# A change to a kernel

A Trainium2 kernel in Tile for eight cores. Each change is traced through the code before it is run; then its result is given, and at the end why.

## The inputs

From the reference program:

~~~python
D_MODEL = 2048
BATCH = 1
SEQ = 256
DEPTH = 1
CHUNK = 64
NORM_EPS = 1e-6
GDN_HEADS = 8
GDN_HEAD_DIM = 128
GDN_WIDTH = GDN_HEADS * GDN_HEAD_DIM
GDN_CONV = 4
ATT_HEADS = 8
ATT_HEAD_DIM = 128
ATT_WIDTH = ATT_HEADS * ATT_HEAD_DIM
ATT_LEFT_CHUNKS = 8
BAND = (ATT_LEFT_CHUNKS + 1) * CHUNK
REL_MAX = 256
REL_SIZE = REL_MAX + CHUNK
D_FF = 5504
IN_SPLIT = (GDN_WIDTH, GDN_WIDTH, GDN_WIDTH, GDN_WIDTH, GDN_HEADS, GDN_HEADS,
            ATT_WIDTH, ATT_WIDTH, ATT_WIDTH, D_MODEL, D_MODEL)
IN_WIDTH = sum(IN_SPLIT)
kernel_name = "hybrid_gdn_chunkattn_macaron_block"
_drawn_inputs = setup_float32
def setup_float32(seed: int = 0) -> dict:
    key = jax.random.key(0)
    ks = jax.random.split(key, 24)
    f32 = jnp.float32
    L = DEPTH
    nrm = lambda k, shape, fan_in: jax.random.normal(k, shape, f32) * (fan_in ** -0.5)
    gain = lambda k, shape: 1.0 + 0.02 * jax.random.normal(k, shape, f32)
    dt = jnp.exp(jax.random.uniform(ks[8], (L, GDN_HEADS), f32, math.log(1e-3), math.log(1e-1)))
    return {
        "x": jax.random.normal(ks[0], (BATCH, SEQ, D_MODEL), f32),
        "ffn1_norm": gain(ks[1], (L, D_MODEL)),
        "ffn1_w_gate": nrm(ks[2], (L, D_MODEL, D_FF), D_MODEL),
        "ffn1_w_up": nrm(ks[3], (L, D_MODEL, D_FF), D_MODEL),
        "ffn1_w_down": nrm(ks[4], (L, D_FF, D_MODEL), D_FF),
        "mix_norm": gain(ks[5], (L, D_MODEL)),
        "w_in": nrm(ks[6], (L, D_MODEL, IN_WIDTH), D_MODEL),
        "gdn_conv": nrm(ks[7], (L, GDN_CONV, 3 * GDN_WIDTH), GDN_CONV),
        "gdn_A_log": jnp.log(jax.random.uniform(ks[9], (L, GDN_HEADS), f32, 1.0, 16.0)),
        "gdn_dt_bias": dt + jnp.log(-jnp.expm1(-dt)),
        "gdn_out_norm": gain(ks[10], (L, GDN_HEAD_DIM)),
        "att_q_norm": gain(ks[11], (L, ATT_HEAD_DIM)),
        "att_k_norm": gain(ks[12], (L, ATT_HEAD_DIM)),
        "att_rel_bias": 0.1 * jax.random.normal(ks[13], (L, ATT_HEADS, REL_SIZE), f32),
        "w_branch_gdn": nrm(ks[14], (L, GDN_WIDTH, D_MODEL), GDN_WIDTH),
        "w_branch_att": nrm(ks[15], (L, ATT_WIDTH, D_MODEL), ATT_WIDTH),
        "w_out": nrm(ks[16], (L, D_MODEL, D_MODEL), D_MODEL),
        "ffn2_norm": gain(ks[17], (L, D_MODEL)),
        "ffn2_w_gate": nrm(ks[18], (L, D_MODEL, D_FF), D_MODEL),
        "ffn2_w_up": nrm(ks[19], (L, D_MODEL, D_FF), D_MODEL),
        "ffn2_w_down": nrm(ks[20], (L, D_FF, D_MODEL), D_FF),
    }
def setup_float32(seed=0):
    import zlib
    import numpy as np
    out = dict(_drawn_inputs(seed))
    spreads = {}
    factors = {'ffn1_norm': 5.903,
     'mix_norm': 5.132,
     'gdn_out_norm': 8.0,
     'att_q_norm': 8.0,
     'att_k_norm': 8.0,
     'att_rel_bias': 29.238,
     'ffn2_norm': 22.304}
    for name, (base, spread) in spreads.items():
        noise = np.random.default_rng([zlib.crc32(name.encode()), seed]).standard_normal(out[name].shape)
        drawn = base * np.exp(spread * noise) if base else spread * noise
        out[name] = __import__('jax').numpy.asarray(drawn.astype(out[name].dtype))
    for name, factor in factors.items():
        out[name] = (out[name] * factor).astype(out[name].dtype)
    return out
def setup_inputs():
    return {k: jnp.asarray(v).astype(jnp.bfloat16) for k, v in setup_float32(0).items()}
~~~

## The kernel

This version passes the check below. Parts that the changes do not touch are left out, as marked.

~~~python
import ml_dtypes
import numpy as np
import concourse.bass as bass
from concourse import mybir
F32 = mybir.dt.float32
BF = mybir.dt.bfloat16
H16 = mybir.dt.float16
ACT = mybir.ActivationFunctionType
OP = mybir.AluOpType
AX = mybir.AxisListType
ALL = ("core_a", "core_b", "hbm")
T = 256
EPS = 1e-6
NF = 5
TAIL = 48
def input_shard_spec():
    col = (None, None, ALL)
    return {
        "ffn1_w_gate": col, "ffn1_w_up": col, "ffn1_w_down": col,
        "ffn2_w_gate": col, "ffn2_w_up": col, "ffn2_w_down": col,
        "w_branch_gdn": col, "w_branch_att": col, "w_out": col,
        "mix_norm": (None, ALL), "ffn2_norm": (None, ALL),
        "gdn_A_log": (None, ALL), "gdn_dt_bias": (None, ALL),
        "att_rel_bias": (None, ALL, None),
    }
def _tables():
    sel = np.zeros((8, 128, 2), np.float32)
    for p in range(8):
        for r in range(8):
            sel[p, r * 16 + p, 0] = 1
            sel[p, r * 16 + 8 + p, 1] = 1
    return sel
def kernel(tc, ins, outs):
    nc = tc.nc
    PE, DVE, SC, GP, SP = nc.tensor, nc.vector, nc.scalar, nc.gpsimd, nc.sync
    G = [list(range(8))]
# ... lines 37 to 41 left out
    with contextlib.ExitStack() as es:
        sb = es.enter_context(tc.sbuf_pool(name="sb", bufs=1))
        ps = es.enter_context(tc.psum_pool(name="ps", bufs=1))
        def S(shape, dt, name, tag=None, bufs=None):
            kw = {}
            if tag:
                kw["tag"] = tag
            if bufs:
                kw["bufs"] = bufs
            return sb.tile(shape, dt, name=name, **kw)
        cnt = [0]
        def acc():
            cnt[0] += 1
            return ps.tile([128, 2, T], F32, name=f"acc{cnt[0]}", tag="acc", bufs=4)
        def misc(shape=(128, 512), dt=F32):
            cnt[0] += 1
            return ps.tile(list(shape), dt, name=f"misc{cnt[0]}", tag="misc", bufs=3)
        def att(shape=(128, 512), dt=F32):
            cnt[0] += 1
            return ps.tile(list(shape), dt, name=f"att{cnt[0]}", tag="att", bufs=1)
        C = {"order": True}
        def pe(i):
            if C["order"]:
                dep(i, C.get("pe"), False)
                C["pe"] = i
            return i
        def mm(o, l, r, start, stop):
            return pe(PE.matmul(o, l, r, start=start, stop=stop))
        def mma(o, l, r, start, stop):
            return pe(PE.matmul(o, l, r, start=start, stop=stop, skip_group_check=True))
        def tr(o, i, ident):
            return pe(PE.transpose(o, i, ident))
        def dep(ins, on, sync=True):
            if on is not None:
                tc.add_manual_dep(ins.ins, on.ins.name, mybir.DependencyInfo(
                    mybir.DependencyClass.Sync if sync else mybir.DependencyClass.NoSync,
                    mybir.DependencyReason.DATA), reason="order")
        flight = []
        def load(dst, src, kb, on=None, window=2048, **kw):
            i = SP.dma_start(out=dst, in_=src, **kw)
            dep(i, on)
            tot = kb
            for j_, k_ in reversed(flight):
                if tot + k_ > window:
                    dep(i, j_)
                    break
                tot += k_
            flight.append((i, kb))
            return i
# ... lines 91 to 94 left out
        def load_x(q):
            SP.dma_start(out=xtt[:, :, q * 512:(q + 1) * 512],
                         in_=ins["x"][0, :, q * 512:(q + 1) * 512].rearrange("(t p) c -> p t c", p=128))
        load_x(0)
        SP.dma_start(out=n1r[:], in_=ins["ffn1_norm"][0, :].rearrange("(k p) -> k p", p=128))
        MC = [(0, 384), (384, 304)]
        def load_gu(pre, i, nm, on=None, split=4, window=2048):
            o, n = MC[i]
            w = S([128, 16, n], BF, f"{pre}{nm}{i}", tag=f"w{nm}{i}")
            k = 16 // split
            parts = []
            for q in range(split):
                parts.append(lambda on=on, q=q: load(w[:, q * k:(q + 1) * k, :], ins[f"{pre}_w_{nm}"][0, q * k * 128:(q + 1) * k * 128, o:o + n]
                                              .rearrange("(k p) c -> p k c", p=128), 4 * n // split, on, window))
            return w, parts
        def issue(parts):
            for f in parts:
                f()
        def load_d(pre, p, on=None, window=2048):
            v = ins[f"{pre}_w_down"][0].rearrange("(r f) c -> f r c", r=8)
            if p < NF:
                w = S([128, 8, 256], BF, f"{pre}dn{p}", tag=f"wdn{p}")
                load(w[:], v[p * 128:p * 128 + 128], 512, on, window)
                return w
            w = S([128, 3, 256], BF, f"{pre}dn{p}", tag=f"wdn{p}")
            vt = ins[f"{pre}_w_down"][0].rearrange("(r f) c -> r f c", r=8)
            for b in range(3):
                load(w[:, b, :], vt[:, 640 + b * 16:656 + b * 16, :], 64, on, window)
            return w
        K = {}
        def consts():
# ... lines 126 to 135 left out
            SP.dma_start(out=wab[:], in_=ins["w_in"][0][bass.ds(pid * 256, 256), 4096:4112].rearrange("(k p) c -> p k c", p=128))
            K.update(xo=xo, cwr=cwr, wab=wab)
        def consts_late():
            sel = S([128, 2], BF, "sel")
# ... lines 140 to 150 left out
            SP.dma_start(out=Hb[:], in_=bass.AP(rel, 64, [[1, 128], [1, 128]]))
            K.update(sel=sel, alog=alog, dtb=dtb, Ha=Ha, Hb=Hb)
        wg1, wu1 = [], []
        for i in range(2):
# ... lines 155 to 165 left out
        win = ins["w_in"][0]
        segs = {"gq": 0, "gk": 1024, "gv": 2048, "gz": 3072, "aq": 4112, "ak": 5136, "av": 6160}
        wi = {}
        xo = K["xo"]
        def load_seg(n, on=None, half=None):
            if n not in wi:
                if n == "av":
                    pr = S([128, 2, 16, 128], BF, "wi_vz", tag="wi_vz")
                    wi["av"], wi["gz"] = pr[:, 0], pr[:, 1]
                else:
                    wi[n] = S([128, 16, 128], BF, "wi_" + n, tag="wi_" + n)
            ks = slice(0, 16) if half is None else slice(half * 4, half * 4 + 4)
            load(wi[n][:, ks, :], win[ks.start * 128:ks.stop * 128, bass.ds(pid * 128 + segs[n], 128)]
                 .rearrange("(k p) c -> p k c", p=128), 1024 if half is None else 256, on)
        def load_gate(n, o, parts=1):
            w = S([128, 16, 256], BF, "wi_" + n)
            m = 16 // parts
            for q in range(parts):
                load(w[:, q * m:(q + 1) * m, :], win[q * m * 128:(q + 1) * m * 128, bass.ds(pid * 256 + o, 256)]
                     .rearrange("(k p) c -> p k c", p=128), 1024 // parts)
            wi[n] = w
        wbr = {}
        def load_br(n, on=None):
            if not wbr:
                C["wbr"] = S([128, 2, 8, 256], BF, "wbr", tag="wup1")
            w = C["wbr"][:, len(wbr)]
            load(w, ins["w_branch_" + n][0].rearrange("(h p) c -> p h c", p=128), 512, on)
            wbr[n] = w
        idb = S([128, 128], BF, "idb")
        GP.memset(idb[:], 1.0)
        GP.affine_select(out=idb[:], in_=idb[:], pattern=[[-1, 128]], compare_op=OP.is_equal, fill=0.0, base=0,
                         channel_multiplier=1)
        idf_t = S([128, 128], F32, "idf")
# ... lines 199 to 211 left out
        def split(hi, lo, src):
            DVE.tensor_copy(out=hi, in_=src)
            return DVE.tensor_tensor(out=lo, in0=src, in1=hi, op=OP.subtract)
        LN = lambda o, i, scale=1.0: sact(out=o, in_=i, func=ACT.Ln, bias=epsc[:], scale=scale)
        def rs(o, i, scale, tmp):
            LN(tmp, i, scale)
            return sact(out=o, in_=tmp, func=ACT.Exp, scale=-0.5)
        def sigmoid(v, src):
            sact(out=v, in_=src, func=ACT.Exp, scale=-1.0)
            sact(out=v, in_=v, func=ACT.Ln, bias=onesf[:, 0:1])
            sact(out=v, in_=v, func=ACT.Exp, scale=-1.0)
        tab = {"pre": None}
        def table(name, after=None):
            i = SC.preload_act_table_set(name)
            dep(i, after, False)
            tab["pre"] = i
        def sact(**kw):
            i = SC.activation(**kw)
            dep(i, tab["pre"], False)
            return i
        tn = ["L128", "L64", "U64", "L32", "U32", "Ld", "Ud", "caus", "J"]
        masks = S([128, len(tn), 128], BF, "masks")
        M = {n: masks[:, i, :] for i, n in enumerate(tn)}
        def make_masks():
            def asel(v, pattern, op, base, cm):
                GP.affine_select(out=v, in_=v, pattern=pattern, compare_op=op, fill=0.0, base=base, channel_multiplier=cm)
            GP.memset(masks[:, 0:5, :], 0.0)
            GP.memset(masks[:, 5:9, :], 1.0)
# ... lines 240 to 292 left out
        def x_sq(q):
            for t in range(2):
                i = sact(out=junk[:], in_=xtt[:, t, q * 512:(q + 1) * 512], func=ACT.Square, accum_out=ssq4[:, t, q:q + 1])
                dep(i, C.get("eva"), False)
                C["eva"] = i
        def x_stats():
            ssq0 = S([128, 2], F32, "ssq0")
            DVE.tensor_reduce(out=ssq0[:], in_=ssq4[:], axis=AX.X, op=OP.add)
            tm0 = S([128, 2], F32, "tm0")
            last_exp = rs(rs0[:], ssq0[:], 1.0 / 2048, tm0[:])
            split(rsh[:, 0], rsh[:, 1], rs0[:])
            table("silu_and_others", last_exp)
        def x_bcast():
            p = misc()
            for t in range(2):
                for s in range(2):
                    mma(p[:, t * 128:(t + 1) * 128], rsh[:, s, t:t + 1].to_broadcast([128, 128]), idb[:],
                        t == 0 and s == 0, s == 1)
            DVE.tensor_copy(out=rbc1[:], in_=p[:, 0:256])
        def ffn_up(pre, wg, wu, rhs_of, halves, rbc, cc, recvs, acts, after=None, mid=None):
            banks, started = {}, set()
            for gi_, ms in enumerate(((0, 1, 2), (3, 4, 5))):
# ... lines 315 to 376 left out
                for m in ms:
# ... lines 378 to 383 left out
                    DVE.tensor_tensor(out=g[:], in0=gp, in1=rbc[0:n], op=OP.mult)
                    C["silu"] = sact(out=g[:], in_=g[:], func=ACT.Silu)
                    DVE.tensor_tensor(out=u[:], in0=up, in1=rb, op=OP.mult)
                    C["evd"] = fin_ = DVE.tensor_tensor(out=a[:], in0=g[:], in1=u[:], op=OP.mult)
# ... lines 388 to 393 left out
        def act_tiles(pre):
            return [S([128, 8 if m < 5 else 3, T], BF, f"{pre}act{m}", tag=f"act{m}") for m in range(6)]
# ... lines 396 to 401 left out
        def coll(shared, n):
            with tc.collective(replica_groups=G, shared_outs=[s_[:] for s_ in shared], sems=n) as cc:
                C["cc"], C["s"] = cc, list(cc.sems)
                yield cc
        cs = es.enter_context(contextlib.ExitStack())
        def open_coll(shared, n):
            cs.close()
            return cs.enter_context(coll(shared, n))
        def send(dst, src, pat="R p f -> S p R f"):
            s = C["s"].pop()
            d = dst if isinstance(dst, bass.AP) else dst[:]
            inc = C["cc"].remote_dma_broadcast_einops(d, src if isinstance(src, bass.AP) else src[:], remote_sem=s, repeat=pat)
            C["cc"].wait_inc(s, inc, acquire=[d])
        wg2, wu2, wd2 = [None] * 2, [None] * 2, [None] * 6
        if True:
            cc = open_coll(acts1 + [x1t, st1, abg], 10)
            recvs = [C["s"].pop() for _ in range(6)]
            def after1(m, on):
                if m >= 3:
                    wd1[m] = load_d("ffn1", m, on, 2048)
                if m == 5:
                    load_seg("gk")
            x_part(0)
            ffn_up("f1", wg1, wu1, lambda kt, h: hT[:, kt, :], [None], rbc1, cc, recvs, acts1, after1)
            consts_late()
            load_seg("gq", None, 0)
            sel, alog, dtb, cwr, Ha, Hb, wab = [K[n] for n in ("sel", "alog", "dtb", "cwr", "Ha", "Hb", "wab")]
            table("natural_log_exp_and_others", C["silu"])
            pn = misc((128, 7), BF)
            tr(pn[:], nrow[:], idb[0:7, 0:7])
# ... lines 432 to 442 left out
            tr(pcw[:], cwr[:], idb[0:12, 0:12])
            DVE.tensor_copy(out=cwf[:].rearrange("p s k -> p (s k)"), in_=pcw[:])
            yb = [acc(), acc()]
            for p, j in ((0, 0), (0, 1), (1, 0), (1, 1), (2, 0), (2, 1), (3, 0), (3, 1), (4, 0), (5, 0), (4, 1), (5, 1)):
                for r in range(8 if p < 5 else 3):
                    mma(yb[j][:, 0, :], wd1[p][:, r, j * 128:(j + 1) * 128], acts1[p][:, r, :],
                        p == 0 and r == 0, p == 5 and r == 2)
            dgt = S([128, 2048], BF, "dgt", tag="wdn0")
            dg = dgt[:].rearrange("p (a b) -> p a b", b=128)
            for s in range(3):
                for k in range(4):
                    DVE.tensor_scalar(out=dg[:, s * 4 + k, :], in0=idb[:], scalar1=cwf[:, s, k:k + 1], scalar2=None, op0=OP.mult)
            def keep_warm(n):
                p = att()
                for _ in range(n):
                    mm(p[:, 0:256], onesb[:], masks[:, 0:2, :], start=True, stop=True)
            def residual_send(pre, yb, coef, base, normf, xall, st, with_ab=None, after=None):
                xT = base
                wc = S([128, 2], F32, pre + "wc")
                DVE.tensor_scalar(out=wc[:], in0=normf, scalar1=coef, scalar2=None, op0=OP.mult)
                xw = [S([128, T], F32, pre + f"xw{j}", tag="ffg", bufs=2) for j in range(2)]
                for j in range(2):
                    DVE.tensor_scalar(out=xw[j][:], in0=base[:, j, :], scalar1=normf[:, j:j + 1], scalar2=None,
                                      op0=OP.mult)
                pay = [S([128, T], BF, pre + f"pay{j}", tag=f"pay{j}") for j in range(2)]
                sq = S([128, 2, T], BF, pre + "sq", tag="sq")
                sp_ps = misc()
                if with_ab is not None:
                    ab_ps = misc()
                for j in range(2):
                    pi = DVE.scalar_tensor_tensor(out=pay[j][:], in0=yb[j][:, 0, :], scalar=wc[:, j:j + 1],
                                                  in1=xw[j][:], op0=OP.mult, op1=OP.add)
                    send(xall[j], pay[j])
                    if j == 1:
                        for i in (1, 2):
                            load_seg("gq", pi, i)
                    DVE.scalar_tensor_tensor(out=xT[:, j, :], in0=yb[j][:, 0, :], scalar=coef, in1=base[:, j, :],
                                             op0=OP.mult, op1=OP.add)
                    sact(out=sq[:, j, :], in_=xT[:, j, :], func=ACT.Square)
                    if j == 1:
                        keep_warm(3)
                    mma(sp_ps[:, 0:256], onesb[:], sq[:, j, :], j == 0, j == 1)
                    if with_ab is not None:
                        mma(ab_ps[0:16, 0:256], with_ab[:, j, :], pay[j][:], j == 0, j == 1)
                ss = S([1, 2, T], BF, pre + "ss", tag="ss")
                split(ss[:, 0], ss[:, 1], sp_ps[0:1, 0:256])
                send(st, ss, "R p h f -> S (R h p) f")
                if with_ab is not None:
                    abp = S([16, 2, T], BF, pre + "abp")
                    pi = split(abp[:, 0], abp[:, 1], ab_ps[0:16, 0:256])
                    send(abg, abp, "R p h f -> S (R p) h f")
                between()
                if after:
                    after(1, pi)
                return xT
            def stats(st, rbc, on):
                p = misc()
                dep(mm(p[:, 0:256], onesb[0:16, :], st, start=True, stop=True), on, False)
                C["exp"] = rs(rbc, p[:, 0:256], 1.0 / 2048, rbc)
            def stats_col(pre, st):
                p = misc()
                for t in range(2):
                    mm(p[:, t:t + 1], st[:, t * 128:(t + 1) * 128], onesb[0:16, 0:1], start=True, stop=True)
                tm = S([128, 2], F32, pre + "tm")
                rc = S([128, 2], F32, pre + "rc")
                rs(rc[:], p[:, 0:2], 1.0 / 2048, tm[:])
                return rc
            def after_x1(j, on):
                load_seg("gq", on, 3)
                load_gate("ga", 9232, 4)
                load_seg("gv")
                load_seg("aq")
            bA = acc()
            def between():
                for r in range(8):
                    mma(bA[:, 0, :], wi["gk"][:, 2 * r, :], x1all[0][:, r, :], r == 0, False)
            x1T = residual_send("x1", yb, 0.5, xoT, nmixf, x1all, st1, wab, after_x1)
            for n in ("ak", "av", "gz"):
                load_seg(n)
            load_gate("gg", 7184)
            wo = S([128, 16, 256], BF, "wo")
            load_br("att")
            load_br("gdn")
            load(wo[:], ins["w_out"][0].rearrange("(k p) c -> p k c", p=128), 1024)
            g0, g0p = load_gu("ffn2", 0, "gate", None, 4, 2048)
            u0, u0p = load_gu("ffn2", 0, "up", None, 4, 2048)
            wg2[0], wu2[0] = g0, u0
            opened = set()
            H = [slice(0, 128), slice(128, 256)]
            def first(bank):
                st = bank.name not in opened
                opened.add(bank.name)
                return st
            def proj(bank, h, w, j, rs_=range(8)):
                for r in rs_:
                    mma(bank[:, h, :], w[:, 2 * r + j, :], x1all[j][:, r, :], first(bank), j == 1 and r == 7)
            def projv(bank, h, w, j, t):
                for r in range(8):
                    mma(bank[:, h, H[t]], x1all[j][:, r, H[t]], w[:, 2 * r + j, :], first(bank), j == 1 and r == 7)
            units, done = [], set()
            def unit(name, size, fn):
                units.append((name, size, fn))
            def fill(n):
                while n > 0 and units:
                    name, size, fn = units.pop(0)
                    fn()
                    done.add(name)
                    n -= size
            def need(name):
                while name not in done:
                    assert units, name
                    fill(1)
            B = {}
            def bank(n):
                if n not in B:
                    B[n] = acc()
                return B[n]
            def proj_units(n, bn, h):
                for j in range(2):
                    for x in range(2):
                        unit(f"{n}{j}{x}", 4, lambda j=j, x=x: proj(bank(bn), h, wi[n], j, range(4 * x, 4 * x + 4)))
            AR = {}
            dsz = {F32: 4, BF: 2, H16: 2}
            def arena(name, tag, nbytes):
                AR[name] = [S([128, nbytes // 2], BF, "ar_" + name, tag=tag), 0, nbytes]
            def V(name, dt, *shape):
                if name not in AR:
                    arena(name, "wi_" + name, 4096)
                t_, o, cap = AR[name]
                n = int(np.prod(shape))
                nb = n * dsz[dt]
                assert o + nb <= cap, (name, o, nb, cap)
                AR[name][1] = o + nb
                v = t_[:, o // 2:(o + nb) // 2]
                if dt is not BF:
                    v = v.bitcast(dt)
                if len(shape) == 2:
                    v = v.rearrange("p (a b) -> p a b", b=shape[1])
                elif len(shape) == 3:
                    v = v.rearrange("p (a b c) -> p a b c", b=shape[1], c=shape[2])
                return v
            T_ = {}
            def att_norm():
                aqk = V("gq", F32, 2, 256)
                DVE.tensor_tensor(out=aqk, in0=B["C"][:], in1=rbc2[:].unsqueeze(1).to_broadcast([128, 2, T]), op=OP.mult)
                asq = V("gv", BF, 512)
                sact(out=asq, in_=aqk.rearrange("p s t -> p (s t)"), func=ACT.Square)
                T_.update(aqk=aqk, asq=asq)
            def att_norm2():
                p = att()
                mm(p[:], onesb[:], T_["asq"], start=True, stop=True)
                arn = V("gq", F32, 2, 256)
                arnf = arn.rearrange("p s t -> p (s t)")
                rs(arnf, p[:], 1.0 / 128, arnf)
                wqf = S([128, 2], F32, "wqf")
                DVE.tensor_scalar(out=wqf[:, 0:1], in0=nf[:, 4:5], scalar1=float(128 ** -0.5), scalar2=None, op0=OP.mult)
                DVE.tensor_copy(out=wqf[:, 1:2], in_=nf[:, 5:6])
                aqh = V("gk", H16, 2, 256)
                for s in range(2):
                    DVE.scalar_tensor_tensor(out=aqh[:, s, :], in0=T_["aqk"][:, s, :], scalar=wqf[:, s:s + 1],
                                             in1=arn[:, s, :], op0=OP.mult, op1=OP.mult)
                T_["aqh"] = aqh
            def att_v():
                vtok = S([128, 2, 128], H16, "vtok", tag="ffa3")
                for t in range(2):
                    DVE.tensor_scalar(out=vtok[:, t, :], in0=B["A"][:, 1, H[t]], scalar1=rc2[:, t:t + 1],
                                      scalar2=None, op0=OP.mult)
                T_["vtok"] = vtok
            def att_scores():
                aqh = T_["aqh"]
                p = att()
                sc = [p[:, 0:128], p[:, 128:384]]
                mma(sc[0], aqh[:, 0, H[0]], aqh[:, 1, H[0]], True, False)
                mma(sc[0], Ha[:], Jb, False, True)
                mma(sc[1], aqh[:, 0, H[1]], aqh[:, 1, :], False, False)
                mma(sc[1][:, H[0]], Hb[:], Jb, False, True)
                mma(sc[1][:, H[1]], Ha[:], Jb, False, True)
                T_["prb"] = []
                for qt in range(2):
                    nm = S([128, 1], F32, f"nm{qt}")
                    DVE.tensor_reduce(out=nm[:], in_=sc[qt], axis=AX.X, op=OP.max, negate=True)
                    l = S([128, 1], F32, f"l{qt}")
                    pr = V("gk", F32, (qt + 1) * 128)
                    sact(out=pr, in_=sc[qt], func=ACT.Exp, bias=nm[:], accum_out=l[:])
                    DVE.reciprocal(out=l[:], in_=l[:])
                    prb = S([128, (qt + 1) * 128], H16, f"prb{qt}")
                    DVE.tensor_scalar(out=prb[:], in0=pr, scalar1=l[:, 0:1], scalar2=None, op0=OP.mult)
                    T_["prb"].append(prb)
            def att_tr():
                pt = att((128, 3, 128), H16)
                for i, (qt, kb) in enumerate(((0, 0), (1, 0), (1, 1))):
                    tr(pt[:, i, :], T_["prb"][qt][:, H[kb]], idh)
                PT = S([128, 3, 128], H16, "PT")
                DVE.tensor_copy(out=PT[:], in_=pt[:])
                T_["PT"] = PT
            def att_out():
                vtok, PT = T_["vtok"], T_["PT"]
                p = att()
                mma(p[:, 0:128], vtok[:, 0, :], PT[:, 0, :], True, True)
                mma(p[:, 128:256], vtok[:, 0, :], PT[:, 1, :], False, False)
                mma(p[:, 128:256], vtok[:, 1, :], PT[:, 2, :], False, True)
                oatt = S([128, T], BF, "oatt", tag="ffa0")
                i = DVE.tensor_copy(out=oatt[:], in_=p[:, 0:256])
                send(oatt_all, oatt)
                g0p[0](i)
                u0p[0](i)
            def z_gate():
                zf = V("gv", F32, 256)
                DVE.tensor_tensor(out=zf, in0=B["D"][:, 0, :], in1=rbc2[:], op=OP.mult)
                ze = V("gv", F32, 256)
                sigmoid(ze, zf)
                DVE.scalar_tensor_tensor(out=zf, in0=zf, scalar=nf[:, 6:7], in1=ze, op0=OP.mult, op1=OP.mult)
                T_["zf"] = zf
            def gate_mm(h, n, c, j):
                b = bank("G" + n)[:].rearrange("p a (b t) -> p (a b) t", t=128)
                s = 2 * h + c
                for r in range(8):
                    mma(b[:, s, :], wi[n][:, 2 * r + j, c * 128:c * 128 + 128], x1all[j][:, r, H[h]], first(bank("G" + n)),
                        j == 1 and r == 7)
            gates = {}
            def gate_fin(n, h):
                s_ = V("aq", F32, 2, 128)
                DVE.tensor_tensor(out=s_, in0=B["G" + n][:, :, H[h]] if n == "ga" else
                                  B["G" + n][:, h, :].rearrange("p (b t) -> p b t", t=128),
                                  in1=rbc2[:, H[h]].unsqueeze(1).to_broadcast([128, 2, 128]), op=OP.mult)
                sigmoid(s_, s_)
                gates[n, h] = s_
            def ga_part(c, q):
                b = bank("Gga")
                for r in (2 * q, 2 * q + 1):
                    for j in range(2):
                        mma(b[:, c, :], wi["ga"][:, 2 * r + j, c * 128:c * 128 + 128], x1all[j][:, r, :], first(b),
                            j == 1 and r == 7)
            proj_units("gq", "B", 0)
            for q in range(4):
                for c in range(2):
                    unit(f"ga{c}{q}", 4, lambda c=c, q=q: ga_part(c, q))
            proj_units("gv", "B", 1)
            proj_units("aq", "C", 0)
            proj_units("ak", "C", 1)
            unit("A1", 0, att_norm)
            for j in range(2):
                for t in range(2):
                    unit(f"av{j}{t}", 4, lambda j=j, t=t: projv(bank("A"), 1, wi["av"], j, t))
                    if (j, t) == (0, 1):
                        unit("A2", 2, att_norm2)
            unit("A3", 0, att_v)
            unit("ga0", 0, lambda: gate_fin("ga", 0))
            proj_units("gz", "D", 0)
            units.insert(-3, ("A4", 3, att_scores))
            for h in range(2):
                for c in range(2):
                    for j in range(2):
                        unit(f"gg{h}{c}{j}", 4, lambda h=h, c=c, j=j: gate_mm(h, "gg", c, j))
            for a_, b_, n_, f_ in (("A5", "gg001", 2, att_tr), ("z", "gg001", 0, z_gate), ("A6", "gg011", 2, att_out)):
                units.insert([u[0] for u in units].index(b_), (a_, n_, f_))
            B["A"] = bA
            opened.add(bA.name)
            proj(bA, 0, wi["gk"], 1)
            rbc2 = S([128, T], F32, "rbc2")
            stats(st1[:], rbc2[:], None)
            for i in range(6):
                arena(f"s{i}", f"act{i}", 4096)
            arena("big", "big8a", 8192)
            nA = S([128, 1], F32, "nA")
            sact(out=nA[:], in_=alog[:], func=ACT.Exp)
            bsct = S([128, 2048], BF, "bsct", tag="wdn1")
            bscf = bsct[:]
            xp = bscf[:, 0:3 * (4 + T)].rearrange("p (s t) -> p s t", s=3)
            DVE.memset(xp[:, :, 0:4], 0.0)
            y = {}
            cps = {}
            src = {"q": (0, "B", 0), "k": (1, "A", 0), "v": (2, "B", 1)}
            def conv_in(n):
                s, b, h = src[n]
                DVE.tensor_tensor(out=xp[:, s, 4:4 + T], in0=B[b][:, h, :], in1=rbc2[:], op=OP.mult)
            def conv(n):
                s = src[n][0]
                cps[n] = misc()
                o = cps[n][:, 0:256]
                for k in range(4):
                    mma(o, dg[:, s * 4 + k, :], xp[:, s, k + 1:k + 1 + T], k == 0, k == 3)
            def silu(n):
                o = cps[n][:, 0:256]
                e = V("big", F32, 256)
                sigmoid(e, o)
                y[n] = V("s3", H16, 256)
                DVE.tensor_tensor(out=y[n], in0=e, in1=o, op=OP.mult)
            qk = {}
            sqs = bscf[:, 784:784 + 512]
            def l2sq(n):
                sq_ = sqs[:, 0:256] if n == "k" else sqs[:, 256:512]
                sact(out=sq_, in_=y[n], func=ACT.Square)
                return sq_
            def l2n(n, sq_):
                p = misc()
                mm(p[:, 0:256], onesb[:], sq_, start=True, stop=True)
                rn = V("big", F32, 256)
                LN(rn, p[:, 0:256])
                if n == "q":
                    sact(out=rn, in_=rn, func=ACT.Exp, scale=-0.5, bias=lnq[:])
                else:
                    sact(out=rn, in_=rn, func=ACT.Exp, scale=-0.5)
                qk[n] = V("s3", H16, 256)
                DVE.tensor_tensor(out=qk[n], in0=y[n], in1=rn, op=OP.mult)
            conv_in("k")
            rc2 = stats_col("s1", st1)
            psm = misc()
            for t in range(2):
                for s in range(2):
                    mma(psm[:, t * 2:t * 2 + 2], abg[:, s, t * 128:(t + 1) * 128], sel[:], t == 0 and s == 0, s == 1)
            oatt_all = S([128, 8, T], BF, "oatt_all", tag="of0")
            ogdn_all = S([128, 2, 8, 128], BF, "ogdn_all", tag="of1")
            mall = S([128, 2, 8, 2, 128], BF, "mall", tag="wgate1")
            x2all = S([128, 2, 8, 2, 128], BF, "x2all", tag="xa")
            st2 = S([16, 2, 128], BF, "st2", tag="stx")
            open_coll([oatt_all, ogdn_all, mall, x2all, st2], 9)
            need("gq01")
            conv("k")
            abc = S([128, 2, 2], F32, "abc")
            for t in range(2):
                DVE.tensor_scalar(out=abc[:, :, t], in0=psm[:, t * 2:t * 2 + 2], scalar1=rc2[:, t:t + 1], scalar2=None, op0=OP.mult)
            af, bfv = abc[:, 0, :], abc[:, 1, :]
            zz = S([128, 2], F32, "zz")
            DVE.tensor_scalar(out=zz[:], in0=af, scalar1=dtb[:, 0:1], scalar2=None, op0=OP.add)
            za = S([128, 2], F32, "za")
# ... lines 769 to 776 left out
            sigmoid(beta[:], bfv)
            silu("k")
            sq_ = l2sq("k")
            need("gq11")
            fill(4)
            conv_in("q")
            U = M["caus"]
            gcs = S([128, 2, 2], BF, "gcs")
# ... lines 785 to 791 left out
            pg = misc()
            fill(4)
            for t in range(2):
                for s in range(2):
# ... lines 796 to 798 left out
                mm(pg[:, 256 + t * 128:384 + t * 128], betah[:, t:t + 1].to_broadcast([128, 128]), idh, start=True, stop=True)
            pgG = pg[:, 0:256].rearrange("p (t i) -> p t i", t=2)
            pgB = pg[:, 256:512].rearrange("p (t i) -> p t i", t=2)
            bc2 = lambda m: m.unsqueeze(1).to_broadcast([128, 2, 128])
            d32 = V("s0", F32, 2, 128)
            for t in range(2):
                sact(out=d32[:, t, :], in_=pgG[:, t, :], func=ACT.Abs, scale=-1.0, bias=Gc[:, t:t + 1])
            E = V("s0", H16, 2, 128)
            sact(out=E, in_=d32, func=ACT.Exp, scale=-1.0)
            bU = V("s1", H16, 2, 128)
            DVE.tensor_tensor(out=bU, in0=pgB, in1=bc2(M["Ud"]), op=OP.mult)
            bL = V("s1", H16, 2, 128)
            for t in range(2):
                DVE.tensor_scalar(out=bL[:, t, :], in0=M["Ld"], scalar1=beta[:, t:t + 1], scalar2=None, op0=OP.mult)
            EM, Lm = {}, {}
            for o, a_ in (("L", bL), ("U", bU)):
                EM[o + "d"] = V("s1", H16, 2, 128)
                DVE.tensor_tensor(out=EM[o + "d"], in0=a_, in1=E, op=OP.mult)
            fill(8)
            l2n("k", sq_)
            need("ga13")
            kT = qk["k"]
            pk = misc()
            for t in range(2):
                ts = slice(t * 128, (t + 1) * 128)
                mm(pk[:, ts], kT[:, ts], kT[:, ts], start=True, stop=True)
            kkv = pk[:, 0:256].rearrange("p (t i) -> p t i", t=2)
            fill(8)
            conv("q")
            for s in range(2):
                mma(psm[:, 10:11], onesb[:], gcs[:, s, 0:1], s == 0, s == 1)
            silu("q")
            sq_ = l2sq("q")
            PW = [V("s4", H16, 2, 2, 128) for _ in range(2)]
            XX = [V("s4", H16, 2, 2, 128) for _ in range(2)]
            DVE.tensor_tensor(out=PW[0][:, 0], in0=kkv, in1=EM["Ld"], op=OP.mult)
            DVE.tensor_tensor(out=PW[0][:, 1], in0=kkv, in1=EM["Ud"], op=OP.mult)
            kks = V("s5", H16, 2, 128)
            SC.copy(out=kks, in_=kkv)
            bc4 = idh.unsqueeze(1).unsqueeze(1).to_broadcast([128, 2, 2, 128])
            DVE.tensor_tensor(out=XX[0], in0=bc4, in1=PW[0], op=OP.subtract)
            eT = V("s2", H16, 2, 128)
            DVE.tensor_tensor(out=eT, in0=E, in1=pgB, op=OP.mult)
            eL = V("s2", H16, 2, 128)
            for t in range(2):
                DVE.tensor_scalar(out=eL[:, t, :], in0=E[:, t, :], scalar1=beta[:, t:t + 1], scalar2=None, op0=OP.mult)
            def lm(n):
                for o, a_ in (("L", eL), ("U", eT)):
                    if n + o == "128U":
                        continue
                    EM[o + n] = V("s1" if n != "64" else "s0", H16, 2, 128)
                    GP.tensor_tensor(out=EM[o + n], in0=a_, in1=bc2(M[o + n]), op=OP.mult)
                    Lm[o + n] = V("s5", H16, 2, 128)
                    GP.tensor_tensor(out=Lm[o + n], in0=kks, in1=EM[o + n], op=OP.mult)
            def prod(lev, lhs, rhs):
                p = misc()
                pv = p[:].rearrange("p (s t i) -> p s t i", s=2, t=2)
                for sd in range(2):
                    for t in range(2):
                        mm(pv[:, sd, t], lhs[:, 1 - sd, t], rhs[:, sd, t], start=True, stop=True)
                return pv
            def power(lev):
                pv = prod(lev, PW[lev % 2], PW[lev % 2])
                for sd in range(2):
                    SC.copy(out=PW[(lev + 1) % 2][:, sd], in_=pv[:, sd])
            def accum(lev):
                pv = prod(lev, PW[lev % 2], XX[(lev + 1) % 2])
                DVE.tensor_tensor(out=XX[lev % 2], in0=pv, in1=XX[(lev + 1) % 2], op=OP.add)
            power(0)
            lm("32")
            need("gv11")
            conv_in("v")
            fill(4)
            conv("v")
            power(1)
            accum(1)
            silu("v")
            fill(8)
            l2n("q", sq_)
            qT = qk["q"]
            power(2)
            fill(4)
            accum(2)
            fill(8)
            accum(3)
            lm("64")
            lm("128")
            cT = V("s2", H16, 2, 128)
            GP.tensor_tensor(out=cT, in0=E, in1=bc2(M["caus"]), op=OP.mult)
            eG1 = V("s0", H16, 128)
            sact(out=eG1, in_=pgG[:, 1, :], func=ACT.Exp)
            kd0 = S([128, 1], F32, "kd0")
            DVE.tensor_tensor(out=kd0[:], in0=psm[:, 10:11], in1=Gc[:, 0:1], op=OP.subtract)
            sact(out=kd0[:], in_=kd0[:], func=ACT.Exp)
            beG = S([128, 1], F32, "beG")
            sact(out=beG[:], in_=Gc[:, 1:2], func=ACT.Exp)
            DVE.tensor_tensor(out=beG[:], in0=beG[:], in1=beta[:, 1:2], op=OP.mult)
            fill(8)
            Tm, Tt = XX[1][:, 0], XX[1][:, 1]
            AqT = None
            for n in ("32", "64", "128"):
                last = n == "128"
                X = V("big", H16, 2, 128)
                p = misc()
                pv = p[:, 0:256].rearrange("p (t i) -> p t i", t=2)
                for t in range(2):
                    mm(pv[:, t], Lm["L" + n][:, t, :], Tt[:, t, :], start=True, stop=True)
                DVE.tensor_scalar(out=X, in0=pv, scalar1=-1.0, scalar2=None, op0=OP.mult)
                if not last:
                    Y = V("big", H16, 2, 128)
                    p2 = misc()
                    pv2 = p2[:, 0:256].rearrange("p (t i) -> p t i", t=2)
                    for t in range(2):
                        mm(pv2[:, t], Lm["U" + n][:, t, :], Tm[:, t, :], start=True, stop=True)
                    sact(out=Y, in_=pv2, func=ACT.Copy, scale=-1.0)
                fill(4)
                nT = V("s3", H16, 2, 128)
                p = misc()
                pv = p[:, 0:256].rearrange("p (t i) -> p t i", t=2)
                for t in range(2):
                    mm(pv[:, t], Tm[:, t, :], X[:, t, :], start=True, stop=True)
                DVE.tensor_tensor(out=nT, in0=pv, in1=Tt, op=OP.add)
                if not last:
                    nM = V("s2", H16, 2, 128)
                    p2 = misc()
                    pv2 = p2[:, 0:256].rearrange("p (t i) -> p t i", t=2)
                    for t in range(2):
                        mma(pv2[:, t], idh, Tm[:, t, :], t == 0, False)
                    for t in range(2):
                        mma(pv2[:, t], Tt[:, t, :], Y[:, t, :], False, True)
                    SC.copy(out=nM, in_=pv2)
                    Tm = nM
                Tt = nT
                fill(8)
                if n == "64":
                    p = misc((128, 512), H16)
                    for t in range(2):
                        tr(p[:, t * 128:(t + 1) * 128], kT[:, t * 128:(t + 1) * 128], idh)
                        tr(p[:, 256 + t * 128:384 + t * 128], y["v"][:, t * 128:(t + 1) * 128], idh)
                    kdec0 = V("s0", H16, 128)
                    DVE.tensor_scalar(out=kdec0, in0=p[:, 0:128], scalar1=kd0[:, 0:1], scalar2=None, op0=OP.mult)
                    vb0 = V("s0", H16, 128)
                    DVE.tensor_scalar(out=vb0, in0=p[:, 256:384], scalar1=beta[:, 0:1], scalar2=None, op0=OP.mult)
                    vk1 = V("s5", H16, 2, 128)
                    DVE.tensor_scalar(out=vk1[:, 0, :], in0=p[:, 384:512], scalar1=beta[:, 1:2], scalar2=None, op0=OP.mult)
                    DVE.tensor_scalar(out=vk1[:, 1, :], in0=p[:, 128:256], scalar1=beG[:, 0:1], scalar2=None, op0=OP.mult)
            u0 = V("s2", H16, 128)
            p0 = misc()
            mm(p0[:, 0:128], Tt[:, 0, :], vb0, start=True, stop=True)
            uw1 = V("s2", H16, 2, 128)
            p1 = misc()
            mm(p1[:, 0:256], Tt[:, 1, :], vk1, start=True, stop=True)
            DVE.tensor_copy(out=u0, in_=p0[:, 0:128])
            SC.copy(out=uw1, in_=p1[:, 0:256].rearrange("p (t i) -> p t i", t=2))
            qg1 = V("s0", H16, 128)
            DVE.tensor_tensor(out=qg1, in0=qT[:, 128:256], in1=eG1, op=OP.mult)
            pq = misc()
            for t in range(2):
                ts = slice(t * 128, (t + 1) * 128)
                mm(pq[:, ts], kT[:, ts], qT[:, ts], start=True, stop=True)
            AqT = V("s1", H16, 2, 128)
            DVE.tensor_tensor(out=AqT, in0=pq[:, 0:256].rearrange("p (t i) -> p t i", t=2), in1=cT, op=OP.mult)
            fill(4)
            S1 = V("s5", H16, 128)
            p0 = misc()
            mm(p0[:, 0:128], kdec0, u0, start=True, stop=True)
            po = [misc(), None]
            mma(po[0][:, 0:128], u0, AqT[:, 0, :], True, True)
            HT = V("s5", H16, 128)
            p1 = misc()
            mm(p1[:, 0:128], uw1[:, 1, :], AqT[:, 1, :], start=True, stop=True)
            SC.copy(out=S1, in_=p0[:, 0:128])
            DVE.tensor_tensor(out=HT, in0=qg1, in1=p1[:, 0:128], op=OP.subtract)
            need("z")
            zf = T_["zf"]
            osq = S([128, T], BF, "osq", tag="ffa2")
            orn = V("gk", F32, 256)
            oz = V("gv", F32, 256)
            og = [S([128, 128], BF, f"og{h}", tag=f"ffa{1 + 3 * h}") for h in range(2)]
            def gdn_out(h):
                sact(out=osq[:, H[h]], in_=po[h][:, 0:128], func=ACT.Square)
                DVE.tensor_tensor(out=oz[:, H[h]], in0=po[h][:, 0:128], in1=zf[:, H[h]], op=OP.mult)
            def gdn_out2(h):
                pn2 = misc()
                mm(pn2[:, 0:128], onesb[:], osq[:, H[h]], start=True, stop=True)
                rs(orn[:, H[h]], pn2[:, 0:128], 1.0 / 128, orn[:, H[h]])
                i = DVE.tensor_tensor(out=og[h][:], in0=oz[:, H[h]], in1=orn[:, H[h]], op=OP.mult)
                send(ogdn_all[:, h], og[h])
                return i
            gdn_out(0)
            fill(4)
            po[1] = misc()
            mma(po[1][:, 0:128], uw1[:, 0, :], AqT[:, 1, :], True, False)
            mma(po[1][:, 0:128], S1, HT, False, True)
            gdn_out2(0)
            gdn_out(1)
            fill(4)
            ogi = gdn_out2(1)
            g0p[1](ogi)
            need("gg011")
            gate_fin("gg", 0)
        x1w = [S([128, T], F32, f"x1w{j}", tag="ffg", bufs=2) for j in range(2)]
        for j in range(2):
            DVE.tensor_scalar(out=x1w[j][:], in0=x1T[:, j, :], scalar1=nf2f[:, j:j + 1], scalar2=None, op0=OP.mult)
        mg = [S([128, 2, 128], BF, f"mg{h}", tag=f"mgfo{h}") for h in range(2)]
        def br_att(h):
            b = acc()
            for j in range(2):
                for r in range(8):
                    mma(b[:, j, 0:128], wbr["att"][:, r, j * 128:(j + 1) * 128], oatt_all[:, r, H[h]], first(b), r == 7)
            t1[h] = V("ak", F32, 2, 128)
            DVE.tensor_tensor(out=t1[h], in0=b[:, :, 0:128], in1=gates["ga", h], op=OP.mult)
        def br_gdn(h):
            b = acc()
            bv = b[:, :, 0:128]
            for j in range(2):
                for r in range(8):
                    mma(bv[:, j, :], wbr["gdn"][:, r, j * 128:(j + 1) * 128], ogdn_all[:, h, r, :], first(b), r == 7)
            t_ = V("ak", F32, 2, 128)
            DVE.tensor_tensor(out=t_, in0=bv, in1=gates["gg", h], op=OP.mult)
            i = DVE.tensor_tensor(out=mg[h][:], in0=t_, in1=t1[h], op=OP.add)
            send(mall[:, h].rearrange("p r j t -> p r (j t)"), mg[h][:].rearrange("p j t -> p (j t)"))
            return i
        t1 = [None, None]
        if True:
            br_att(0)
            fill(8)
            gate_fin("ga", 1)
            mgi = br_gdn(0)
            need("gg111")
            gate_fin("gg", 1)
            u0p[1](mgi)
# ... lines 1031 to 1036 left out
            def x2_tok(t):
                p = misc()
                pv = p[:, 0:256].rearrange("p (j c) -> p j c", j=2)
                for j in range(2):
                    tr(pv[:, j, :], x2T[:, j, H[t]], idf)
                DVE.tensor_copy(out=x2k[:, t], in_=pv)
# ... lines 1043 to 1069 left out
            def x2_ss(h):
                sp_ps = misc()
                for j in range(2):
                    mma(sp_ps[:, 0:128], onesb[:], sqh[h][:, j, :], j == 0, j == 1)
                ss = S([1, 2, 128], BF, f"x2ss{h}", tag=f"ss{h}")
                split(ss[:, 0], ss[:, 1], sp_ps[0:1, 0:128])
                send(st2[:, h, :], ss, "R p s f -> S (R s p) f")
# ... lines 1077 to 1084 left out
            def rhs2(kt, h):
                return x2all[:, :, kt // 2, kt % 2, :] if h is None else x2all[:, h, kt // 2, kt % 2, :]
            def mid(on, m):
                if m < 2:
                    x2_ss(m)
                    return
                stats(st2[:].rearrange("r h t -> r (h t)"), rbc3[:], on)
                table("silu_and_others", C["exp"])
            fin = S([128, 2, 2048], BF, "fin", tag="wi_vz")
            acts2 = act_tiles("f2")
            def second():
                cc = open_coll(acts2 + [fin], 9)
                return cc, [C["s"].pop() for _ in range(6)], acts2
# ... lines 1098 to 1100 left out
        for i, (t, c0, n) in enumerate(pieces):
# ... lines 1102 to 1107 left out
            DVE.scalar_tensor_tensor(out=fo[:], in0=yb[:, 0, 0:n], scalar=0.5,
                                     in1=x2k[:, t].rearrange("p j c -> p (j c)")[:, c0:c0 + n], op0=OP.mult, op1=OP.add)
            f_ = fin[:, t].rearrange("p (r c) -> p r c", c=256)
            send(f_[:, :, c0:c0 + n], fo)
            if c0 + n == 256:
                SP.dma_start(out=out[0, t * 128:(t + 1) * 128, :], in_=fin[:, t])
~~~

## The check

Each version is built for the chip and then run in the instruction-level simulator with its race detector on. The run must end, and the outputs must be finite and agree with the reference within bounds. A version can fail by a data race, a semaphore race, a deadlock, NaN or inf, wrong values, a read of memory that it has not written, or a refusal by the build. The simulator fills memory that was never written with NaN and refuses most reads of bytes that still belong to an earlier tile. Tile gives a tile its slot at its first write; tiles of one tag take their slots in the order in which the code first writes them, while other ready work may be reordered; a deadlock over slots is found when the kernel is built. The race detector takes semaphore waits and drains, with what follows from them, as order. Queue order serves between TensorE's matmuls and transposes, except in the row-tile case below; on another engine it does not order a compute instruction's write after an earlier compute instruction's read, whatever the distance. It also counts as data races, when nothing orders them, two engines on one PSUM bank and 32-partition quadrant, reads included; two matmuls from different row tiles of one tiling mode into one bank and quadrant; and two Pool instructions in which different Q7 cores both read or both write the same 16 partitions, the cores being counted from each operand's start partition. A wait on an engine's compute instruction covers its earlier compute instructions. Most reads of SBUF or PSUM bytes last written under another tensor's name are refused, padding included.

## Change 1, to the kernel above

~~~diff
--- before.py
+++ after.py
@@ -510,14 +510,13 @@
             def after_x1(j, on):
                 load_seg("gq", on, 3)
                 load_gate("ga", 9232, 4)
-                load_seg("gv")
                 load_seg("aq")
             bA = acc()
             def between():
                 for r in range(8):
                     mma(bA[:, 0, :], wi["gk"][:, 2 * r, :], x1all[0][:, r, :], r == 0, False)
             x1T = residual_send("x1", yb, 0.5, xoT, nmixf, x1all, st1, wab, after_x1)
-            for n in ("ak", "av", "gz"):
+            for n in ("ak", "av", "gv", "gz"):
                 load_seg(n)
             load_gate("gg", 7184)
             wo = S([128, 16, 256], BF, "wo")
@@ -585,13 +584,14 @@
             def att_norm():
                 aqk = V("gq", F32, 2, 256)
                 DVE.tensor_tensor(out=aqk, in0=B["C"][:], in1=rbc2[:].unsqueeze(1).to_broadcast([128, 2, T]), op=OP.mult)
-                asq = V("gv", BF, 512)
+                arn = V("gq", BF, 1024)
+                asq = arn[:, 0:512]
                 sact(out=asq, in_=aqk.rearrange("p s t -> p (s t)"), func=ACT.Square)
-                T_.update(aqk=aqk, asq=asq)
+                T_.update(aqk=aqk, asq=asq, arn=arn.bitcast(F32).rearrange("p (s t) -> p s t", s=2))
             def att_norm2():
                 p = att()
                 mm(p[:], onesb[:], T_["asq"], start=True, stop=True)
-                arn = V("gq", F32, 2, 256)
+                arn = T_["arn"]
                 arnf = arn.rearrange("p s t -> p (s t)")
                 rs(arnf, p[:], 1.0 / 128, arnf)
                 wqf = S([128, 2], F32, "wqf")
@@ -677,25 +677,23 @@
             for q in range(4):
                 for c in range(2):
                     unit(f"ga{c}{q}", 4, lambda c=c, q=q: ga_part(c, q))
-            proj_units("gv", "B", 1)
             proj_units("aq", "C", 0)
             proj_units("ak", "C", 1)
             unit("A1", 0, att_norm)
             for j in range(2):
                 for t in range(2):
                     unit(f"av{j}{t}", 4, lambda j=j, t=t: projv(bank("A"), 1, wi["av"], j, t))
-                    if (j, t) == (0, 1):
-                        unit("A2", 2, att_norm2)
             unit("A3", 0, att_v)
+            proj_units("gv", "B", 1)
             unit("ga0", 0, lambda: gate_fin("ga", 0))
             proj_units("gz", "D", 0)
-            units.insert(-3, ("A4", 3, att_scores))
             for h in range(2):
                 for c in range(2):
                     for j in range(2):
                         unit(f"gg{h}{c}{j}", 4, lambda h=h, c=c, j=j: gate_mm(h, "gg", c, j))
-            for a_, b_, n_, f_ in (("A5", "gg001", 2, att_tr), ("z", "gg001", 0, z_gate), ("A6", "gg011", 2, att_out)):
-                units.insert([u[0] for u in units].index(b_), (a_, n_, f_))
+            for n_, b_, z_, f_ in (("A2", "av10", 2, att_norm2), ("A4", "gv10", 3, att_scores), ("A5", "gz01", 2, att_tr),
+                                   ("A6", "gz11", 2, att_out), ("z", "gg001", 0, z_gate)):
+                units.insert([u[0] for u in units].index(b_), (n_, z_, f_))
             B["A"] = bA
             opened.add(bA.name)
             proj(bA, 0, wi["gk"], 1)
@@ -866,13 +864,9 @@
                 DVE.tensor_tensor(out=XX[lev % 2], in0=pv, in1=XX[(lev + 1) % 2], op=OP.add)
             power(0)
             lm("32")
-            need("gv11")
-            conv_in("v")
-            fill(4)
-            conv("v")
+            fill(8)
             power(1)
             accum(1)
-            silu("v")
             fill(8)
             l2n("q", sq_)
             qT = qk["q"]
@@ -930,6 +924,12 @@
                     Tm = nM
                 Tt = nT
                 fill(8)
+                if n == "32":
+                    need("gv11")
+                    conv_in("v")
+                    fill(4)
+                    conv("v")
+                    silu("v")
                 if n == "64":
                     p = misc((128, 512), H16)
                     for t in range(2):
~~~

### Trace

**Step 1. The hunks in order.**
- Hunk 1: `load_seg("gv")` leaves `after_x1` and goes between `av` and `gz`. It touches tag `wi_gv`, the SP queue and the `flight` window.
- Hunk 2: `asq` leaves arena `gv` and becomes the first 512 BF elements of a 1024-element piece of arena `gq`. `arn` becomes an F32 view of that whole piece.
- Hunk 3: the `gv` projection units (bank B, half 1) move after A3. A4, A5 and A6 get new positions. It touches PSUM tags `acc` and `att`.
- Hunk 4: `conv_in("v")`, `conv("v")` and `silu("v")` leave the power section, and a `fill(8)` stands there.
- Hunk 5: those calls return at the end of trip `n == "32"`. They touch bank B, one `misc` slot, `xp`, `dg`, and arenas `big` and `s3`.

**Step 2. The gv load.** `load_seg("gv")` takes the `else` arm and makes its own `[128, 16, 128]` tile. No line in between writes tag `wi_gv`. Could its `dep` form a cycle? With `on` None, `load` only adds edges to entries already in `flight`, so edges point backwards. The `av` trip sets both `wi["av"]` and `wi["gz"]`, so `gz` still finds its tile. The first reader is `gv00`, whose matmul depends on the four-byte-simple chain of this one DMA. Left-out lines that run before `load_seg` is defined cannot call it. This closes.

**Step 3. Arena gq in bytes.** `aqk` is 512 F32 elements, 2048 bytes, at offset 0. `V("gq", BF, 1024)` is 2048 bytes at offset 2048, and `o + nb` = 4096 against `cap` 4096, so the assertion holds. `dt is not BF` is false, so `arn` is a plain `[128, 1024]` slice. `asq` is `[128, 512]` BF, bytes 2048 to 3071. `bitcast(F32)` gives `[128, 512]`, and the rearrange gives `[128, 2, 256]`, the shape `arn` had before. Nothing else draws on `gq`. The arena's first write is in A1, after the four `gq` units that read `wi["gq"]`.

**Step 4. Overlap of asq and arn.** Does `LN` destroy `asq` before the matmul reads it? ACT writes `asq` with Square, PE reads it in `mm(p[:], onesb[:], T_["asq"], ...)`, and `rs(arnf, p[:], ...)` makes ACT read `p` and write `arnf`. ACT must wait for that single matmul in order to read `p`, and it is the only reader of `asq`. The write after read is therefore ordered by the data dependency itself. The Ln fills all 512 F32 elements before the in-place Exp reads them, so no byte is read as BF remains. The products for `aqh` then read `arn` only. All names belong to one tile. No fault here.

**Step 5. Arena gv.** It now holds `zf`, `ze` and `oz`, 3 × 1024 = 3072 of 4096 bytes. Is the weight tile still being read when the arena takes the slot? The first `V("gv")` is in `z_gate`, inserted before `gg001`, which is behind `gv11`. The slot passes after the last gv matmul.

**Step 6. The unit list and inserts.** The list becomes: gq ×4, ga ×8, aq ×4, ak ×4, A1, av00, av01, A2, av10, av11, A3, gv00, gv01, A4, gv10, gv11, ga0, gz00, A5, gz01, gz10, A6, gz11, gg000, z, gg001, and on to gg111. Every name given to `index` exists when it is sought. A4 follows A2 (`aqh`), A5 follows A4 (`prb`), and A6 follows A3 (`vtok`) and A5 (`PT`).

**Step 7. Running the fills.**
- Up to `need("ga13")`, the gq and ga units are gone. The `fill(8)` before `conv("q")` pops aq00 and aq01.
- The new `fill(8)` pops aq10 and aq11. After `accum(1)`, ak00 and ak01. `fill(4)` pops ak10. The next `fill(8)` pops ak11, A1, av00.
- Before the loop: av01, A2, av10.
- Trip 32: av11, then A3, gv00, gv01. `need("gv11")` pops A4, gv10, gv11. The `fill(4)` pops ga0 and gz00.
- Trip 64: A5, gz01, then gz10, A6, gz11.
- Trip 128: gg000, then z, gg001, gg010.
- After it: gg011, gg100, gg101, and later gg110, gg111.

`need("z")` and `need("gg011")` find their names done. `gate_fin("gg", 0)` therefore reads finished slots 0 and 1 of `Ggg`. A6 runs after the second `open_coll`, and its pop still precedes both `ogdn_all` pops.

**Step 8. The acc slots, four banks.** First writes come in the order bA, B, Gga, C, D, Ggg. With B held longer, can D or Ggg starve? At gz00 the live ones are B and Gga; C was released by A1's `DVE.tensor_tensor`, and bA by A3. D takes one slot and Ggg the other. B is no longer needed by either, and its reader `conv_in("v")` is in any case ahead of gz00 in the code. `br_att(0)` then finds the slots of B and D. No cycle forms.

**Step 9. Bank B contents.** `first(bank)` gave start only to gq00's first matmul, which cleared the bits of the whole bank, as the Trainium skill's PSUM page states for `first_mm`. The columns of half 1 are untouched until gv00, whose first matmul overwrites and whose later ones add. Half 0 was read by `conv_in("q")` earlier, and no start flag falls on B again. `conv_in("v")` reads after gv11. The values agree.

**Step 10. misc and att slots.** `misc` has three. `psm` is last read for `kd0` and `pg` for `eG1`, both before the loop. At the end of trip 32, each `p` and `p2` has had its evacuation issued, so `conv("v")` gets a slot, and `silu("v")` frees it without needing a further one. In the power section only one slot remains beside `psm` and `pg`; one product at a time uses it, and one user fewer is there now. `att` has one slot; A2, A4, A5 and A6 each read theirs out before the next writes.

**Step 11. Operands of the moved convolution.** `xp[:, 2, 4:]` is written by `conv_in("v")`, its first four columns by the early memset. `dg` was filled before `residual_send`. No printed line before trip 32 first writes another tile of tags `wdn0` or `wdn1`. `y["v"]` is first read in trip 64's `tr`, after `silu("v")` in trip 32. Arena `s3`: 3 × 512 + 2 × 512 + 3 × 512 = 4096. Arena `big`: 3072 + 2048 + 1536 + 1024 = 7680 of 8192. The order of the pieces changes, the totals do not.

**Step 12. Weighing.** The removed lines carry no explicit semaphore waits; their dependencies follow the tiles. The riskiest new access is ACT's write of `arn` over `asq`; `rs(arnf, p[:], ...)` closes it, because it reads the matmul's own result. Next is the longer hold of B, closed by the early release of C and bA. No fault was found; the forecast is a pass.

Verdict before the run: it passes the check (chance of passing: 90 in 100).

### Result

The version passed the check.

## Why change 1 passed

A near version deadlocked:

~~~text
concourse.bass_interp.DeadlockException: Deadlock detected!
Tile ar_gv_1003 (needed by I-1004, InstActivation from kernel.py::229) is waiting for a slot of tag 'wi_gv' of pool 'sb' (bufs=1); all of that tag's slots are held by wi_gv_741.
If the tiles on a line above must be live at the same time, raise bufs= for their tag or give some of them another tag.
Core 0, ins I-1042, InstMatmult from kernel.py::69 deadlocked waiting for instruction I-1004, InstActivation from kernel.py::229 to complete in instruction I-1042
Core 0, ins I-1043, InstActivation from kernel.py::229 deadlocked waiting for instruction I-1042, InstMatmult from kernel.py::69 to complete in instruction I-1043
[cut]
~~~

From that version to this one:

~~~diff
--- before.py
+++ after.py
@@ -585,11 +585,12 @@
                 aqk = V("gq", F32, 2, 256)
                 DVE.tensor_tensor(out=aqk, in0=B["C"][:], in1=rbc2[:].unsqueeze(1).to_broadcast([128, 2, T]), op=OP.mult)
-                asq = V("gv", BF, 512)
+                arn = V("gq", BF, 1024)
+                asq = arn[:, 0:512]
                 sact(out=asq, in_=aqk.rearrange("p s t -> p (s t)"), func=ACT.Square)
-                T_.update(aqk=aqk, asq=asq)
+                T_.update(aqk=aqk, asq=asq, arn=arn.bitcast(F32).rearrange("p (s t) -> p s t", s=2))
             def att_norm2():
                 p = att()
                 mm(p[:], onesb[:], T_["asq"], start=True, stop=True)
-                arn = V("gq", F32, 2, 256)
+                arn = T_["arn"]
                 arnf = arn.rearrange("p s t -> p (s t)")
                 rs(arnf, p[:], 1.0 / 128, arnf)
~~~

The easiest place to break was A1. `att_norm` now runs before `gv00` to `gv11`, yet arena `gv` shares tag `wi_gv` with the weight tile those units read. Rule, from the code and the message: `sb` has `bufs=1`, so the arena gets the slot only once the weight tile's last reader is done.

The near version kept `asq = V("gv", BF, 512)`. Its message names the pair: `ar_gv_1003`, needed by activation I-1004, waits for a slot held by `wi_gv_741`. By the code, I-1004 is A1's Square, the activation that first writes arena `gv`, I-1042 the `mm(p[:], onesb[:], T_["asq"], ...)` of A2, and I-1043 the Ln after it. `pe()` chains every matmul to the previous one, and `gv00` follows A2. So the readers that would free `wi_gv_741` stand behind a matmul that waits for the Square.

`arn = V("gq", BF, 1024)` with `asq = arn[:, 0:512]` breaks the circle. Tag `wi_gq` was last read by `gq11`, units earlier, and 2048 + 2048 bytes fit the 4096. The first `V("gv")` is now in `z_gate`, before `gg001` and behind `gv11`. Ln's overwrite of `asq` is safe, since `rs(arnf, p[:], ...)` reads the result of the only matmul that reads `asq`.

On a chip. No chip run of this version is shown, and a pass in the simulator leaves that open.

The trace in hindsight. Step 5 decided it: arena `gv` is first written in `z_gate`, behind `gv11`, so the slot passes after the last gv matmul. Step 3 supplied the other half, the 4096 bytes of `gq`. Step 12 ranked the overwrite of `asq` as the riskiest access; the near run shows that the slot of `wi_gv` was the tighter one.

Step 8 is false in "At gz00 the live ones are B and Gga": `conv_in("v")`, B's last reader, is written before the `fill(4)` that pops `gz00`, so only Gga still has a reader to come. Its conclusion stands. Step 4 is too narrow in "The products for `aqh` then read `arn` only": each product also reads `aqk` and `wqf`. Its point, that nothing reads `asq` after the matmul, stands.

The fill walk of step 7 recounts on the printed lines; left-out lines could hold further calls. The pass settles the doubts over the `acc` and `misc` slots.

To carry over. When a change moves a weight's matmuls later, find the first write of any scratch tile sharing that weight's tag, and check that it does not feed a matmul chained ahead of the weight's last reader.
